# Order of the last corner's two DVE subtractions and the PE waits before that corner's matmuls

A Trainium2 kernel in raw Bass, reviewed for correctness before it was run.

## The reference

~~~python
import jax, jax.numpy as jnp
from jax import lax
import numpy as np
D_MODEL = 1024
BATCH = 1
SEQ = 256
DEPTH = 1
MEM_LEN = 256
MOBA_HEADS = D_MODEL // 128
MOBA_HEAD_DIM = 64
MOBA_WIDTH = MOBA_HEADS * MOBA_HEAD_DIM
MOBA_BLOCK = 256
MOBA_TOPK = 3
MOBA_Q_CHUNK = 32
GLA_HEADS = 4
GLA_VAL_DIM = (D_MODEL // 2) // GLA_HEADS
GLA_KEY_DIM = GLA_VAL_DIM // 2
GLA_K_WIDTH = GLA_HEADS * GLA_KEY_DIM
GLA_V_WIDTH = GLA_HEADS * GLA_VAL_DIM
GLA_GATE_RANK = 16
GLA_GATE_TEMP = 16.0
GLA_CHUNK = 64
MIX_WIDTH = MOBA_WIDTH + GLA_V_WIDTH
IN_SPLITS = (MOBA_WIDTH, MOBA_WIDTH, MOBA_WIDTH, GLA_K_WIDTH, GLA_K_WIDTH, GLA_V_WIDTH, GLA_V_WIDTH, GLA_GATE_RANK)
IN_WIDTH = 3 * MOBA_WIDTH + 2 * GLA_K_WIDTH + 2 * GLA_V_WIDTH + GLA_GATE_RANK
XATTN_HEADS = 4
XATTN_HEAD_DIM = D_MODEL // XATTN_HEADS
D_FF = 4 * D_MODEL
LN_EPS = 1e-5
RMS_EPS = 1e-6
DEEPNORM_ALPHA = (2.0 * DEPTH) ** 0.25
DEEPNORM_BETA = (8.0 * DEPTH) ** -0.25
kernel_name = "hymba_moba_gla_deepnorm_layer"
def _heads(t, n_heads):
    b, s, _ = t.shape
    return t.reshape(b, s, n_heads, -1).transpose(0, 2, 1, 3)
def _merge(t):
    b, h, s, d = t.shape
    return t.transpose(0, 2, 1, 3).reshape(b, s, h * d)
def _layer_norm(x, g, b):
    xf = x.astype(jnp.float32)
    mu = jnp.mean(xf, axis=-1, keepdims=True)
    var = jnp.mean(jnp.square(xf - mu), axis=-1, keepdims=True)
    return ((xf - mu) * lax.rsqrt(var + LN_EPS) * g + b).astype(x.dtype)
def _alibi_slopes(n_heads):
    return 2.0 ** (-8.0 * jnp.arange(1, n_heads + 1, dtype=jnp.float32) / n_heads)
def _moba(q, k, v):
    B, H, S, dh = q.shape
    s_pad = -(-S // MOBA_BLOCK) * MOBA_BLOCK
    pad = [(0, 0), (0, 0), (0, s_pad - S), (0, 0)]
    q, k, v = jnp.pad(q, pad), jnp.pad(k, pad), jnp.pad(v, pad)
    nb = s_pad // MOBA_BLOCK
    topk = min(MOBA_TOPK, nb)
    scale = dh ** -0.5
    slopes = _alibi_slopes(H)
    kb = k.reshape(B, H, nb, MOBA_BLOCK, dh)
    vb = v.reshape(B, H, nb, MOBA_BLOCK, dh)
    kmean = jnp.mean(kb.astype(jnp.float32), axis=3)
    gate = jnp.einsum('bhsd,bhnd->bhsn', q.astype(jnp.float32), kmean)
    qblk = jnp.arange(s_pad) // MOBA_BLOCK
    past = jnp.arange(nb)[None, :] < qblk[:, None]
    gate = jnp.where(past, gate, -jnp.inf)
    gval, gidx = lax.top_k(gate, topk)
    gvalid = jnp.isfinite(gval)
    bi = jnp.arange(B)[:, None, None, None]
    hi = jnp.arange(H)[None, :, None, None]
    blk_off = jnp.arange(MOBA_BLOCK)
    def chunk(c):
        t0 = c * MOBA_Q_CHUNK
        qc = lax.dynamic_slice_in_dim(q, t0, MOBA_Q_CHUNK, axis=2)
        idx = lax.dynamic_slice_in_dim(gidx, t0, MOBA_Q_CHUNK, axis=2)
        valid = lax.dynamic_slice_in_dim(gvalid, t0, MOBA_Q_CHUNK, axis=2)
        tpos = t0 + jnp.arange(MOBA_Q_CHUNK)
        blk = t0 // MOBA_BLOCK
        k_own = lax.dynamic_index_in_dim(kb, blk, axis=2, keepdims=False)
        v_own = lax.dynamic_index_in_dim(vb, blk, axis=2, keepdims=False)
        dist_own = tpos[:, None] - (blk * MOBA_BLOCK + blk_off)[None, :]
        s_own = jnp.einsum('bhqd,bhkd->bhqk', qc, k_own).astype(jnp.float32) * scale
        s_own = s_own - slopes[:, None, None] * dist_own.astype(jnp.float32)
        s_own = jnp.where(dist_own >= 0, s_own, -jnp.inf)
        k_sel = kb[bi, hi, idx]
        v_sel = vb[bi, hi, idx]
        dist_sel = tpos[:, None, None] - (idx[..., None] * MOBA_BLOCK + blk_off)
        s_sel = jnp.einsum('bhqd,bhqjkd->bhqjk', qc, k_sel).astype(jnp.float32) * scale
        s_sel = s_sel - slopes[None, :, None, None, None] * dist_sel.astype(jnp.float32)
        s_sel = jnp.where(valid[..., None], s_sel, -jnp.inf)
        s_all = jnp.concatenate([s_own, s_sel.reshape(B, H, MOBA_Q_CHUNK, topk * MOBA_BLOCK)], axis=-1)
        p = jax.nn.softmax(s_all, axis=-1).astype(v.dtype)
        p_own = p[..., :MOBA_BLOCK]
        p_sel = p[..., MOBA_BLOCK:].reshape(B, H, MOBA_Q_CHUNK, topk, MOBA_BLOCK)
        o = jnp.einsum('bhqk,bhkd->bhqd', p_own, v_own) + jnp.einsum('bhqjk,bhqjkd->bhqd', p_sel, v_sel)
        return o
    out = lax.map(chunk, jnp.arange(s_pad // MOBA_Q_CHUNK))
    out = out.transpose(1, 2, 0, 3, 4).reshape(B, H, s_pad, dh)
    return out[:, :, :S].astype(q.dtype)
def _gla(q, k, v, log_a):
    B, H, S, dk = q.shape
    dv = v.shape[-1]
    C = GLA_CHUNK
    n = S // C
    def to_chunks(t):
        return t.astype(jnp.float32).reshape(B, H, n, C, t.shape[-1]).transpose(2, 0, 1, 3, 4)
    xs = (to_chunks(q * (dk ** -0.5)), to_chunks(k), to_chunks(v), to_chunks(log_a))
    causal = jnp.tril(jnp.ones((C, C), dtype=bool))
    def step(state, inp):
        qc, kc, vc, gc = inp
        b = jnp.cumsum(gc, axis=2)
        o_inter = jnp.einsum('bhtd,bhde->bhte', qc * jnp.exp(b), state)
        diff = b[:, :, :, None, :] - b[:, :, None, :, :]
        decay = jnp.exp(jnp.where(causal[:, :, None], diff, -jnp.inf))
        attn = jnp.einsum('bhtd,bhsd,bhtsd->bhts', qc, kc, decay)
        o_intra = jnp.einsum('bhts,bhse->bhte', attn, vc)
        b_last = b[:, :, -1:, :]
        new_state = jnp.exp(b_last[:, :, 0, :])[..., None] * state + jnp.einsum('bhsd,bhse->bhde', kc * jnp.exp(b_last - b), vc)
        return new_state, o_inter + o_intra
    init = jnp.zeros((B, H, dk, dv), jnp.float32)
    _, out = lax.scan(step, init, xs)
    return out.transpose(1, 2, 0, 3, 4).reshape(B, H, S, dv)
def _hybrid_mixer(h, w_in, w_gate_up, b_gate, gla_norm_g, w_mix_o):
    proj = h @ w_in
    cuts = np.cumsum(IN_SPLITS)[:-1].tolist()
    qa, ka, va, qg, kg, vg, rg, glr = jnp.split(proj, cuts, axis=-1)
    moba_o = _merge(_moba(_heads(qa, MOBA_HEADS), _heads(ka, MOBA_HEADS), _heads(va, MOBA_HEADS)))
    log_a = jax.nn.log_sigmoid((glr @ w_gate_up + b_gate).astype(jnp.float32)) / GLA_GATE_TEMP
    o = _gla(_heads(qg, GLA_HEADS), _heads(kg, GLA_HEADS), _heads(vg, GLA_HEADS), _heads(log_a, GLA_HEADS))
    o = o * lax.rsqrt(jnp.mean(jnp.square(o), axis=-1, keepdims=True) + RMS_EPS) * gla_norm_g
    gla_o = (_merge(o) * jax.nn.silu(rg.astype(jnp.float32))).astype(h.dtype)
    mix = jnp.concatenate([moba_o, gla_o], axis=-1)
    return mix @ w_mix_o
def _mem_xattn(h, mem, w_xq, w_xkv, w_xo):
    q = _heads(h @ w_xq, XATTN_HEADS)
    k, v = jnp.split(mem @ w_xkv, 2, axis=-1)
    k, v = _heads(k, XATTN_HEADS), _heads(v, XATTN_HEADS)
    s = jnp.einsum('bhsd,bhmd->bhsm', q, k).astype(jnp.float32) * (XATTN_HEAD_DIM ** -0.5)
    p = jax.nn.softmax(s, axis=-1).astype(v.dtype)
    return _merge(jnp.einsum('bhsm,bhmd->bhsd', p, v)) @ w_xo
def _sq_relu_mlp(h, w_ff1, w_ff2):
    return jnp.square(jax.nn.relu(h @ w_ff1)) @ w_ff2
def setup_inputs(seed: int = 0) -> dict:
    key = jax.random.key(seed)
    ks = jax.random.split(key, 32)
    f32 = jnp.float32
    def nrm(k, shape, fan_in, gain=1.0):
        return jax.random.normal(k, shape, f32) * (gain * fan_in ** -0.5)
    L = DEPTH
    b = DEEPNORM_BETA
    in_gains = (1.0, 1.0, b, 1.0, 1.0, b, 1.0, 1.0)
    pieces = [nrm(ks[10 + i], (L, D_MODEL, w), D_MODEL, g) for i, (w, g) in enumerate(zip(IN_SPLITS, in_gains))]
    w_in = jnp.concatenate(pieces, axis=-1)
    xkv = jnp.concatenate([nrm(ks[20], (L, D_MODEL, D_MODEL), D_MODEL), nrm(ks[21], (L, D_MODEL, D_MODEL), D_MODEL, b)], axis=-1)
    return {
        "x": jax.random.normal(ks[0], (BATCH, SEQ, D_MODEL), f32),
        "mem": jax.random.normal(ks[1], (BATCH, MEM_LEN, D_MODEL), f32),
        "w_in": w_in,
        "w_gate_up": nrm(ks[2], (L, GLA_GATE_RANK, GLA_K_WIDTH), GLA_GATE_RANK),
        "b_gate": 0.1 * jax.random.normal(ks[3], (L, GLA_K_WIDTH), f32),
        "gla_norm_g": 1.0 + 0.02 * jax.random.normal(ks[4], (L, GLA_VAL_DIM), f32),
        "w_mix_o": nrm(ks[5], (L, MIX_WIDTH, D_MODEL), MIX_WIDTH, b),
        "ln1_g": 1.0 + 0.02 * jax.random.normal(ks[6], (L, D_MODEL), f32),
        "ln1_b": 0.02 * jax.random.normal(ks[7], (L, D_MODEL), f32),
        "w_xq": nrm(ks[8], (L, D_MODEL, D_MODEL), D_MODEL),
        "w_xkv": xkv,
        "w_xo": nrm(ks[9], (L, D_MODEL, D_MODEL), D_MODEL, b),
        "ln2_g": 1.0 + 0.02 * jax.random.normal(ks[22], (L, D_MODEL), f32),
        "ln2_b": 0.02 * jax.random.normal(ks[23], (L, D_MODEL), f32),
        "w_ff1": nrm(ks[24], (L, D_MODEL, D_FF), D_MODEL, b),
        "w_ff2": nrm(ks[25], (L, D_FF, D_MODEL), D_FF, b),
        "ln3_g": 1.0 + 0.02 * jax.random.normal(ks[26], (L, D_MODEL), f32),
        "ln3_b": 0.02 * jax.random.normal(ks[27], (L, D_MODEL), f32),
    }
def reference(x, mem, w_in, w_gate_up, b_gate, gla_norm_g, w_mix_o, ln1_g, ln1_b, w_xq, w_xkv, w_xo, ln2_g, ln2_b, w_ff1, w_ff2, ln3_g, ln3_b):
    for l in range(DEPTH):
        mix = _hybrid_mixer(x, w_in[l], w_gate_up[l], b_gate[l], gla_norm_g[l], w_mix_o[l])
        x = _layer_norm(DEEPNORM_ALPHA * x + mix, ln1_g[l], ln1_b[l])
        xa = _mem_xattn(x, mem, w_xq[l], w_xkv[l], w_xo[l])
        x = _layer_norm(DEEPNORM_ALPHA * x + xa, ln2_g[l], ln2_b[l])
        ff = _sq_relu_mlp(x, w_ff1[l], w_ff2[l])
        x = _layer_norm(DEEPNORM_ALPHA * x + ff, ln3_g[l], ln3_b[l])
    return x
_drawn_inputs = setup_inputs
def setup_inputs(seed=0):
    import zlib
    import numpy as np
    out = dict(_drawn_inputs(seed))
    spreads = {}
    factors = {'w_gate_up': 2.839,
     'b_gate': 7.089,
     'gla_norm_g': 25.296,
     'ln1_g': 2.716,
     'ln1_b': 2.861,
     'ln2_g': 7.664,
     'ln2_b': 7.863,
     'ln3_g': 7.821,
     'ln3_b': 8.73}
    for name, (base, spread) in spreads.items():
        noise = np.random.default_rng([zlib.crc32(name.encode()), seed]).standard_normal(out[name].shape)
        drawn = base * np.exp(spread * noise) if base else spread * noise
        out[name] = __import__('jax').numpy.asarray(drawn.astype(out[name].dtype))
    for name, factor in factors.items():
        out[name] = (out[name] * factor).astype(out[name].dtype)
    return out
~~~

## The kernel before

This version passed the check below.

Parts that the change does not touch are left out, as marked.

~~~python
from contextlib import ExitStack
import numpy as np
import concourse.bass as bass
from concourse import mybir
D = 1024
S = 256
P = 128
HA, DA = 8, 64
HG, DK, DV = 4, 64, 128
CHUNK = 64
RANK = 16
HX, DX = 4, 256
F = 4 * D
GATE_TEMP = 16.0
LN_EPS, RMS_EPS = 1e-5, 1e-6
ALPHA = 2.0 ** 0.25
QA, KA, VA, QG, KG, VG, RG, GL = 0, 512, 1024, 1536, 1792, 2048, 2560, 3072
LEVELS = [64, 32, 16, 8, 4, 2, 1]
SLOPES = [2.0 ** (-8.0 * (h + 1) / HA) for h in range(HA)]
MASKED = -1e36
C_ID, C_DIST, C_MASK = 0, P, P + 3 * P
N_CONST = C_MASK + len(LEVELS) * P
WARM_UP = [512, 512, 128]
PAIRS = 16
A21, A11, A22, A12 = range(4)
KINDS = "SSSSSSSSSSSSSSSL"
S_PAIRS = [q for q in range(PAIRS) if KINDS[q] == "S"]
S_A = {"A11": 0, "A22": 1, "A12": 2, "S3": 3, "S1": 4, "S2": 5, "S4": 6}
N_RAW_A = {"S": 3, "L": 4}
N_A = {"S": 7, "L": 4}
RAW_B = {"B11": 0, "B22": 1, "B21": 2, "B12": 3, "T3": 3}
SUM_B = {"T2": 4, "T1": 5, "T4": 6}
S_PRODUCTS = {"P1": ("A11", "B11"), "P2": ("A12", "B21"), "P3": ("S4", "B22"), "P4": ("A22", "T4"),
              "P5": ("S1", "T1"), "P6": ("S2", "T2"), "P7": ("S3", "T3")}
P_BANK = {"P1": 0, "P2": 3, "P3": 2, "P4": 1, "P5": 4, "P6": 5, "P7": 6}
UP_BANK = [7, 6]
ORDER = ["P1", "P2", "P7", "P3", "P5", "P6", "P4"]
FIRST_ORDER = ["P1", "P2", "P4", "P5", "P6", "P7", "P3"]
SEED_ORDER = ["P4", "P2", "P5", "P3"]
LAST_ORDER = ["P1", "P2", "P3", "P6", "P5", "P7", "P4"]
LAST_S = S_PAIRS[-1]
LAST_CUT = 832
OUT_PIECES = [(1, 0, 512), (0, 0, 512), (0, 512, LAST_CUT), (0, LAST_CUT, 1024)]
# ... lines 44 to 58 left out
CHUNKS = [
# ... lines 60 to 67 left out
N_FRONT = len(CHUNKS)
C_FF1_0 = N_FRONT
MEM_CHUNK = 6
def unit(chunk, half):
    return 1 + 2 * chunk + half + (chunk >= MEM_CHUNK) + (chunk >= C_FF1_0)
MEM_UNIT = unit(MEM_CHUNK, 0) - 1
FIRST_DOWN_UNIT = unit(C_FF1_0, 0) - 1
RAW = 4
POOL_UNITS = [unit(12, 1), unit(C_FF1_0, 1)]
EARLY = 3
EARLY_LOADS = [(0, 1), (1, 2), (2, 3), (3, 4), (4, 5), (5, 6), (6, 8)]
EARLY_ROW = S + 512
EARLY_CUTS = [(0, 0, 1, 0, S), (0, 0, 1, S, S + 256), (0, 0, 1, S + 256, EARLY_ROW)]
# ... lines 81 to 83 left out
WGLR_BEHIND = 5
def early_count(k1, b):
    return 1 + [(cut[2], cut[4]) for cut in EARLY_CUTS].index((k1, b))
EARLY_LEAVES = [3, 6, 8]
def hi_count(u):
# ... lines 89 to 93 left out
FF_UNITS = [("up", 2), ("up", 3), ("down", 1)]
# ... lines 95 to 100 left out
FRONT_FILLS = (
# ... lines 102 to 117 left out
FILL = {}
for _name, _bank in FRONT_FILLS:
    FILL[_name] = (_bank, sum(b == _bank for b, _ in FILL.values()))
CHUNK_END = {0: "kg1", 1: "qa3", 2: "ka3", 3: "va1", 4: "vg1", 5: "rg1", 6: "xk11", 7: "xk31", 8: "xv01",
             10: "mo11", 11: "xv11", 12: "xq11", 13: "xq31", 15: "xo11", C_FF1_0: "hid1"}
ROWS_END = {9: 1, 14: 2}
def build(nc, x, lead, memT, w_in, w_glr, w_gate_up, b_gate, gla_norm_g, w_mix_o, ln1_g, ln1_b, w_xq, w_xkv,
          w_xo, ln2_g, ln2_b, w_ff1, w_ff2, ln3_g, ln3_b, consts, out):
    f32, f32r, i32 = mybir.dt.float32, mybir.dt.float32r, mybir.dt.int32
    ALU, ACT, AX = mybir.AluOpType, mybir.ActivationFunctionType, mybir.AxisListType
# ... lines 128 to 130 left out
    with ctx:
        def sb(name, shape, dt=f32):
            return ctx.enter_context(nc.sbuf_tensor(name, shape, dt))
        def sem(name):
            return ctx.enter_context(nc.semaphore(name))
# ... lines 136 to 142 left out
        X = sb("X", [P, 2, D])
# ... lines 144 to 167 left out
        with ExitStack() as first:
            const = first.enter_context(nc.sbuf_tensor("const", [P, N_CONST], f32))
            probs = first.enter_context(nc.sbuf_tensor("probs", [P, HA * 384], f32))
            probsT = first.enter_context(nc.sbuf_tensor("probsT", [P, HA * 384], f32))
            qk = first.enter_context(nc.sbuf_tensor("qk", [P, 2048], f32))
            values = first.enter_context(nc.sbuf_tensor("values", [P, 2048], f32))
            gla = first.enter_context(nc.sbuf_tensor("gla", [P, 2560], f32))
            att = first.enter_context(nc.sbuf_tensor("att", [P, 1536], f32))
            reset = first.enter_context(nc.sbuf_tensor("reset", [P, 512], f32))
            qkdiag = first.enter_context(nc.sbuf_tensor("qkdiag", [P, 512], f32))
# ... lines 178 to 230 left out
        first_product = emptied[:, 0, :]
        first_and_sixth, with_fifth, with_seventh = [sums_w[:, n * 512:(n + 1) * 512] for n in range(1, 4)]
        rows_difference = with_seventh
        lev_q = [v[:, :].rearrange("p (a r s) -> p a r s", a=4, r=2) for v in (reset, qkdiag)]
        wglr_split = shared("probs", 0, 1024).rearrange("p (k n) -> p k n", k=8)
# ... lines 236 to 239 left out
        bank = [ctx.enter_context(nc.psum_tensor(f"bank{b}", [P, 512], f32)) for b in range(8)]
# ... lines 241 to 282 left out
        first_a_hi, first_a_lo = sem("first_a_hi"), sem("first_a_lo")
        pair_used, product_done, p1_copied, corner_done = map(sem, ("pair_used", "product_done", "p1_copied", "corner_done"))
        corner_full, corner_mid = sem("corner_full"), sem("corner_mid")
        corner_stats_done = sem("corner_stats_done")
        tail_subtracted = sem("tail_subtracted")
        shift_done, right_scaled = sem("shift_done"), sem("right_scaled")
        right_by_gamma, right_normed = sem("right_by_gamma"), sem("right_normed")
# ... lines 290 to 400 left out
        def _(pool):
# ... lines 402 to 455 left out
            def lo_half(u, half):
                cut = slice(half * 1024, (half + 1) * 1024)
                pool.wait_ge(hi_done, hi_count(u))
                pool.tensor_tensor(w_lo[:, 0, 1, cut], half_view(u)[:, cut], w_hi[:, 0, 1, cut].bitcast(f32),
                                   ALU.subtract).then_inc(pool_lo, 1)
            pool.wait_ge(half_done, 1)
# ... lines 462 to 869 left out
        def _(dve):
# ... lines 871 to 1239 left out
                                  down_hi[q % 2][:, 0:2048].bitcast(f32), ALU.subtract).then_inc(down_raw_lo, 1)
            def hidden_piece(q, n):
                return hidden[q % 2][:, n * P:(n + 1) * P]
            def s3_s1_sums(q):
                if q < 2:
                    wait_out(dve, "ht1")
                else:
                    dve.wait_ge(hidden_done, q - 1)
                    dve.wait_ge(a_lo, q - 1)
                v = hidden[q % 2]
                dve.tensor_tensor(v[:, 512:768].rearrange("p (m s) -> p m s", m=2),
                                  hidden_piece(q, 0).unsqueeze(1).to_broadcast([P, 2, P]),
                                  v[:, 128:384].rearrange("p (m s) -> p m s", m=2), ALU.subtract).then_inc(s3_s1_made, 1)
            def s2_sum(q):
                dve.wait_ge(s3_s1_made, q + 1)
                dve.tensor_tensor(hidden_piece(q, 6), hidden_piece(q, 1), hidden_piece(q, 5), ALU.subtract).then_inc(s2_made, 1)
            def s4_sum(q):
                dve.wait_ge(s2_made, q + 1)
                dve.tensor_tensor(hidden_piece(q, 7), hidden_piece(q, 3), hidden_piece(q, 6), ALU.subtract).then_inc(asum_made, 1)
            def wsum_low(q):
                if KINDS[q] != "S":
                    return
                r = s_rank(q)
                dve.wait_ge(wsum_hi, r + 1)
                dve.tensor_tensor(down_lo[q % 2][:, 2048:3584], sums_w[:, 0:1536],
                                  down_hi[q % 2][:, 2048:3584].bitcast(f32), ALU.subtract).then_inc(wsum_lo, 1)
            def add_halves(p):
                dve.wait_ge(up_free, 2 * (p - 2) + 2)
                v = emptied_by[p % 2]
                dve.tensor_tensor(v[:, :, 0:S], v[:, :, 0:S], v[:, :, S:2 * S], ALU.add)\
                    .then_inc(halves_added, 1)
            def hidden_low(p):
                first, width = 512 - N_RAW_A[KINDS[p]] * P, N_A[KINDS[p]] * P
                dve.wait_ge(a_hi, p + 1)
                dve.tensor_tensor(blocks[p % 3][:, 896:896 + width], hidden[p % 2][:, first:first + width],
                                  blocks[p % 3][:, 0:width].bitcast(f32), ALU.subtract).then_inc(a_lo, 1)
            def first_up_low(half):
                dve.wait_ge(up_hi, 1)
                cut = slice(half * 1024, (half + 1) * 1024)
                i = dve.tensor_tensor(w_lo[:, 1, 0, cut], half_view(ff_unit("up", 2))[:, cut],
                                      w_hi[:, 1, 0, cut].bitcast(f32), ALU.subtract)
                if half == 1:
                    i.then_inc(up_lo, 1)
                else:
                    i.then_inc(first_half_lo, 1)
            down_low(0)
            wsum_low(0)
            lo_half(C_FF1_0, 0)
            def first_pieces_low():
                dve.wait_ge(first_a_hi, 1)
                dve.tensor_tensor(blocks[0][:, 896:1280], hidden[0][:, 128:512], blocks[0][:, 0:384].bitcast(f32),
                                  ALU.subtract).then_inc(first_a_lo, 1)
            def first_sums_low():
                dve.wait_ge(a_hi, 1)
                dve.tensor_tensor(blocks[0][:, 1280:1792], hidden[0][:, 512:1024], blocks[0][:, 384:896].bitcast(f32),
                                  ALU.subtract).then_inc(a_lo, 1)
            def first_square(t):
                wait_out(dve, f"hid{t}")
                v = emptied[:, t]
                dve.tensor_tensor(v, v, v, ALU.mult).then_inc(sq_done, 1)
            layer_norm(1, 0, front_banks(0, "xo"))
            half_stats(1, 1, 0, front_banks(1, "xo"))
            xpose(4, "yt00")
            half_stats(1, 1, 1, front_banks(1, "xo"))
            normalize(1, 1, front_banks(1, "xo"))
            first_up_low(0)
            xpose(6, "yt10")
            xpose(7, "yt11")
            dve.wait_ge(first_half_lo, 1)
            first_up_low(1)
            first_square(0)
            wait_full(dve, "cpv3")
            dve.tensor_tensor(rows_difference, X[:, 1, 0:512], X[:, 0, 0:512], ALU.subtract).then_inc(difference_made, 1)
            t2_sum(1)
            up_low(3)
            t1_t4_sums(1)
            first_square(1)
            down_low(1)
            s3_s1_sums(0)
            s3_s1_sums(1)
            first_pieces_low()
            s2_sum(0)
            s2_sum(1)
            s4_sum(0)
            s4_sum(1)
            first_sums_low()
            add_halves(2)
            hidden_low(1)
            wsum_low(1)
            for q in range(1, LAST_S):
                up_low(q + 3)
                s3_s1_sums(q + 1)
                t2_sum(q + 1)
                s2_sum(q + 1)
                t1_t4_sums(q + 1)
                s4_sum(q + 1)
                down_low(q + 1)
                hidden_low(q + 1)
                if q < LAST_S - 1:
                    wsum_low(q + 1)
                    add_halves(q + 2)
            add_halves(LAST_S + 1)
            wsum_low(LAST_S)
            def product(name):
                dve.wait_ge(product_done, LAST_ORDER.index(name) + 1)
                return bank[P_BANK[name]][:, :]
            hidden_low(LAST_S + 1)
            b = product("P2")
            dve.wait_ge(p1_copied, 1)
            dve.tensor_tensor(b, b, first_product, ALU.add).then_inc(corner_done, 1)
            link(dve.tensor_tensor(first_and_sixth, product("P6"), first_product, ALU.add))
            link(dve.tensor_tensor(with_fifth, product("P5"), first_and_sixth, ALU.add))
            b = product("P3")
            dve.tensor_tensor(b, b, with_fifth, ALU.add).then_inc(corner_done, 1)
            link(dve.tensor_tensor(with_seventh, product("P7"), first_and_sixth, ALU.add))
            dve.tensor_tensor(bank[P_BANK["P7"]][:, :], product("P5"), with_seventh, ALU.add).then_inc(corner_done, 1)
            first_stats = stats[:, 0, :, :, :].rearrange("p t c k -> p (t c k)")[:, 0:18]
            second_stats = stats[:, 2, 1, :, :].rearrange("p c k -> p (c k)")
            def corner_stats(n, dst, src):
                dve.wait_ge(corner_full, n + 1)
                dve.bn_stats(dst, src).then_inc(corner_stats_done, 1)
            def mean_and_variance(t, src, done):
                dve.wait_ge(corner_stats_done, done)
                link(dve.bn_aggr(mv[:, 2, t, :], src))
                dve.tensor_scalar(vareps[:, 2, t, :], mv[:, 2, t, 1:2], LN_EPS, None, ALU.add).then_inc(var_done, 1)
            def centred(t, a, b, name):
                v = bank[P_BANK[name]][:, a % 512:a % 512 + b - a]
                dve.scalar_tensor_tensor(v, v, mv[:, 2, t, 0:1], ln3_rows[:, a:b],
                                         ALU.subtract, ALU.mult).then_inc(corner_mid, 1)
            def scaled(n, t, a, b, name):
                dve.wait_ge(rstd_done, 6 - t)
                dve.wait_ge(corner_mid, n)
                dve.scalar_tensor_tensor(X[:, t, a:b], bank[P_BANK[name]][:, a % 512:a % 512 + b - a], rstd[:, 2, t, :],
                                         ln3_rows[:, D + a:D + b], ALU.mult, ALU.add).then_inc(ln_done, 1)
            corner_stats(0, second_stats[:, 6:12], bank[P_BANK["P2"]][:, :])
            corner_stats(1, second_stats[:, 0:6], bank[P_BANK["P3"]][:, :])
            mean_and_variance(1, second_stats, 2)
            dve.wait_ge(ln_in[2], 32)
            centred(1, 0, 512, "P3")
            b, cut = product("P4"), LAST_CUT - 512
            dve.tensor_tensor(bank[P_BANK["P6"]][:, cut:512], with_seventh[:, cut:512], b[:, cut:512],
                              ALU.subtract).then_inc(tail_subtracted, 1)
            dve.wait_ge(tail_subtracted, 1)
            dve.tensor_tensor(b[:, 0:cut], with_seventh[:, 0:cut], b[:, 0:cut], ALU.subtract).then_inc(corner_done, 1)
            scaled(1, 1, 0, 512, "P3")
            corner_stats(2, first_stats[:, 0:6], bank[P_BANK["P7"]][:, :])
            corner_stats(3, first_stats[:, 6:12], bank[P_BANK["P4"]][:, 0:cut])
            corner_stats(4, first_stats[:, 12:18], bank[P_BANK["P6"]][:, cut:512])
            mean_and_variance(0, first_stats, 5)
            centred(0, 0, 512, "P7")
            centred(0, 512, LAST_CUT, "P4")
            scaled(2, 0, 0, 512, "P7")
            centred(0, LAST_CUT, 1024, "P6")
            scaled(3, 0, 512, LAST_CUT, "P4")
            scaled(4, 0, LAST_CUT, 1024, "P6")
        @block.tensor
        def _(pe):
            def begin(name):
                b, before = FILL[name]
                if before:
                    pe.wait_ge(bank_free[b], before)
                return bank[b]
            def full(name):
                return bank_full[FILL[name][0]]
            def three(dst, stat, mov, start, stop, on=False):
                pe.matmul(dst, stat[0], mov[0], start=start, stop=False, skip_group_check=on)
                pe.matmul(dst, stat[0], mov[1], start=False, stop=False, skip_group_check=on)
                return pe.matmul(dst, stat[1], mov[0], start=False, stop=stop, skip_group_check=on)
            def turn(dst, src, first):
                return pe.matmul(dst, src, ident, start=first, stop=True, is_transpose=True, skip_group_check=True)
            def weight(c, k, a, b):
                return [w[:, c % 2, k // 4, (k % 4) * 512 + a:(k % 4) * 512 + b] for w in (w_hi, w_lo)]
            def weight_rows(c, k, a, b):
                return [w[:, c % 2, k // 2, (k % 2) * 1024 + a:(k % 2) * 1024 + b] for w in (w_hi, w_lo)]
            A, B = (actA_hi, actA_lo), (actB_hi, actB_lo)
            def tokens(c, t, src, name, between={}):
                b = begin(name)
                for k in range(8):
                    if t == 0 and k % 4 == 0:
                        wait_lo(pe, unit(c, k // 4))
                    if k in between:
                        between[k]()
                    i = three(b[:, :], [a[:, k, t * P:(t + 1) * P] for a in src], weight(c, k, 0, 512), k == 0, k == 7)
                i.then_inc(full(name), 1)
            def rows(c, part, src, names, base, seeds, between={}):
                for t in range(2):
                    for n in range(2):
                        b = bank[FILL[names[2 * t + n]][0]]
                        if part == 0:
                            pe.wait_ge(seeded, seeds + 2 * t + n + 1)
                        for k in range(4):
                            if t == 0 and n == 0 and k % 2 == 0:
                                wait_lo(pe, unit(c, k // 2))
                            if (2 * t + n, k) in between:
                                between[2 * t + n, k]()
                            i = three(b[:, :], [a[:, base + k, t * P:(t + 1) * P] for a in src],
                                      weight_rows(c, k, n * 512, (n + 1) * 512), False, part == 1 and k == 3, on=True)
                        if part == 1:
                            i.then_inc(full(names[2 * t + n]), 1)
                        elif t == 1 and n == 1:
                            i.then_inc(rows_used, 1)
            ones = nc.const_aps.tensor(1.0, (P, 512), f32)
            for n in WARM_UP:
                pe.matmul(bank[7][:, 0:n], ones[:, 0:P], ones[:, 0:n], start=True, stop=True)
            def wait_hi(u):
                pe.wait_ge(hi_done, hi_count(u))
            def high(c, dst, k, m, act=actA):
                pe.matmul(dst[:, :].rearrange("p (h s) -> p h s", h=2), weight(c, k, m * P, (m + 1) * P)[0],
                          act[:, :, k, :], start=k == 0, stop=False, skip_group_check=True)
            def low(c, dst, k, m, act=actA):
                return pe.matmul(dst[:, S:2 * S], weight(c, k, m * P, (m + 1) * P)[1], act[:, 0, k, :],
                                 start=False, stop=k == 7, skip_group_check=True)
            first_names = ["qg0", "qg1", "kg0", "kg1"]
            banks = [begin(name) for name in first_names]
            b = begin("glr")
            def low_rank(a):
                pe.wait_ge(wglr_lo, 1)
                pe.wait_ge(early_lo, early_count(a + 4, S))
                for k in range(a, a + 4):
                    pe.matmul(b[:, 0:S], wglr_split[:, k, :], actA_hi[:, k, :], start=k == 0, stop=False)
                    i = pe.matmul(b[:, 0:S], wglr_split[:, k, :], actA_lo[:, k, :], start=False, stop=k == 7)
                if a == 4:
                    i.then_inc(full("glr"), 1)
            pe.wait_ge(first_x_hi, 1)
            for m in range(4):
                if m % 2 == 0:
                    pe.wait_ge(early_hi, early_count(1, EARLY_ROW if m else S + 256) - 1)
                pe.matmul(banks[m][:, 0:S], weight(0, 0, m * P, (m + 1) * P)[0], actA_hi[:, 0, :],
                          start=True, stop=False, skip_group_check=True)
            pe.wait_ge(early_lo, early_count(1, S))
            for m in range(4):
                pe.matmul(banks[m][:, S:2 * S], weight(0, 0, m * P, (m + 1) * P)[0], actA_lo[:, 0, :],
                          start=False, stop=False, skip_group_check=True)
            for k in range(8):
                if k >= 6:
                    low_rank(4 * k - 24)
                if k > 0:
                    pe.wait_ge(early_lo, early_count(k + 1 if k < 6 else 8, S))
                    pe.wait_ge(early_hi, early_count(k + 1, EARLY_ROW) - 1)
                    for m in range(4):
                        high(0, banks[m], k, m)
                pe.wait_ge(early_lo, early_count(k + 1, EARLY_ROW))
                for m in range(4):
                    i = low(0, banks[m], k, m)
                    if k == 7:
                        i.then_inc(full(first_names[m]), 1)
            qa = [f"qa{m}" for m in range(4)]
            banks = []
            def queries(half):
                wait_hi(unit(1, half))
                for k in range(4 * half, 4 * half + 4):
                    for m in range(4):
                        if k == 0:
                            banks.append(begin(qa[m]))
                        high(1, banks[m], k, m)
                wait_lo(pe, unit(1, half))
                for k in range(4 * half, 4 * half + 4):
                    for m in range(4):
                        i = low(1, banks[m], k, m)
                        if k == 7:
                            i.then_inc(full(qa[m]), 1)
            queries(0)
            b = begin("z")
            wait_out(pe, "glr")
            pe.wait_ge(wgu_lo, 1)
            for f in range(2):
                i = pe.matmul(b[:, f * S:(f + 1) * S], wgu_split[:, f * P:(f + 1) * P], glrT[:], start=True, stop=True)
            i.then_inc(full("z"), 1)
            queries(1)
            def two_blocks(c, m, names, act=actA, ready=None):
                for n, name in enumerate(names):
                    b = begin(name)
                    for k in range(8):
                        if m + n == 0 and k % 4 == 0:
                            wait_hi(unit(c, k // 4))
                            if ready is not None:
                                ready(k // 4)
                        high(c, b, k, m + n, act)
                for n, name in enumerate(names):
                    for k in range(8):
                        if m + n == 0 and k % 4 == 0:
                            wait_lo(pe, unit(c, k // 4))
                        i = low(c, bank[FILL[name][0]], k, m + n, act)
                    i.then_inc(full(name), 1)
# ... lines 1524 to 1659 left out
                        i = three(b[:, t * S:(t + 1) * S],
                                  [q[:, 2 * h + d, t * P:(t + 1) * P] for q in (cq_hi, cq_lo)],
                                  [k[:, d, :] for k in keys(h)], d == 0, d == 1)
                i.then_inc(full(f"cs{h}"), 1)
            def ctranspose(h):
                b = begin(f"cpt{h}")
                pe.wait_ge(cprob_done, 2 * h + 2)
                for m in range(2):
                    for t in range(2):
                        i = pe.transpose(b[:, m * S + t * P:m * S + (t + 1) * P], cprobs[:, h, t, m * P:(m + 1) * P], ident)
                i.then_inc(full(f"cpt{h}"), 1)
            def cvalues(h):
                b = begin(f"cpv{h}")
                wait_out(pe, f"cpt{h}")
                for d in range(2):
                    for m in range(2):
                        k, at = 4 + 2 * (h // 2) + m, h % 2 * DX + d * P
                        i = three(b[:, d * S:(d + 1) * S],
                                  [v[:, at:at + P] for v in (mem_hi_pieces[k], mem_lo_pieces[k])],
                                  [p[:, h, m, :] for p in (cprobsT_hi, cprobsT_lo)], m == 0, m == 1)
                i.then_inc(full(f"cpv{h}"), 1)
            def normed(name):
                return lambda c: [wait_out(pe, f"{name}{t}{c}") for t in range(2)]
            two_blocks(12, 0, ["xq00", "xq01"], ready=normed("xt"))
            two_blocks(12, 2, ["xq10", "xq11"])
            pe.wait_ge(mem_lo, 4)
            cscore(0)
            two_blocks(13, 0, ["xq20", "xq21"])
            cscore(1)
            ctranspose(0)
            two_blocks(13, 2, ["xq30", "xq31"])
            cscore(2)
            ctranspose(1)
            pe.wait_ge(mem_lo, 6)
            wait_out(pe, "xv10")
            wait_out(pe, "xv11")
            cvalues(0)
            cscore(3)
            cvalues(1)
            ctranspose(2)
            xo = ["xo00", "xo01", "xo10", "xo11"]
            def heads_2_3():
                cvalues(2)
                ctranspose(3)
            rows(14, 0, B, xo, 0, 4, between={
                (0, 0): lambda: wait_out(pe, "cpv0"), (0, 2): lambda: wait_out(pe, "cpv1"),
                (1, 0): heads_2_3, (2, 0): lambda: cvalues(3)})
            wait_out(pe, "cpv2")
            wait_out(pe, "cpv3")
            rows(15, 1, B, xo, 4, 4, between={(3, 2): lambda: transpose_x(1, 0, "yt", [0]), (3, 3): lambda: transpose_x(1, 0, "yt", [1])})
            wait_out(pe, "yt00")
            tokens(C_FF1_0, 0, A, "hid0", between={4: lambda: pe.wait_ge(yT_lo, 1), 6: lambda: transpose_x(1, 1, "yt")})
            wait_out(pe, "yt10")
            tokens(C_FF1_0, 1, A, "hid1", between={4: lambda: wait_out(pe, "yt11")})
            def transpose_hidden(t):
                b = begin(f"ht{t}")
                pe.wait_ge(sq_done, t + 1)
                for m in range(4):
                    i = turn(b[:, m * P:(m + 1) * P], emptied[:, t, m * P:(m + 1) * P], m == 0)
                i.then_inc(full(f"ht{t}"), 1)
            def up_block(p, m, between=None):
                n = 2 * (p - 2) + m
                b = bank[UP_BANK[n] if n < 2 else 7]
                if n < 2:
                    wait_out(pe, ("yt11", "yt10")[n])
                else:
                    pe.wait_ge(up_free, 1 if n == 2 else n)
                hi, lo = (v[:, 1, p % 2, :].rearrange("p (k n) -> p k n", k=8) for v in (w_hi, w_lo))
                for k in range(8):
                    if m == 0 and k == 0:
                        pe.wait_ge(up_hi, p - 1)
                    pe.matmul(b[:, :].rearrange("p (h s) -> p h s", h=2), hi[:, k, m * P:(m + 1) * P], actA[:, :, k, :],
                              start=k == 0, stop=False, skip_group_check=True)
                if between is not None:
                    between()
                for k in range(8):
                    if m == 0 and k == 0:
                        pe.wait_ge(up_lo, p - 1)
                    i = pe.matmul(b[:, S:2 * S], lo[:, k, m * P:(m + 1) * P], actA_hi[:, k, :],
                                  start=False, stop=k == 7, skip_group_check=True)
                i.then_inc(up_full, 1)
            def operands(q, a, b):
                at = S_A[a]
                if q == 0 and a.startswith("A"):
                    pe.wait_ge(first_a_lo, 1)
                else:
                    pe.wait_ge(a_lo, q + 1)
                if b in RAW_B:
                    pe.wait_ge(down_raw_lo, q + 1)
                    at_b = RAW_B[b]
                else:
                    pe.wait_ge(wsum_lo, s_rank(q) + 1)
                    at_b = SUM_B[b]
                cut_a, cut_b = slice(at * P, (at + 1) * P), slice(at_b * 512, (at_b + 1) * 512)
                return ([blocks[q % 3][:, cut_a], blocks[q % 3][:, 896:1792][:, cut_a]],
                        [v[q % 2][:, cut_b] for v in (down_hi, down_lo)])
            def multiply(q, names):
                first = q == S_PAIRS[0]
                for name in names:
                    a, b = S_PRODUCTS[name]
                    stat, mov = operands(q, a, b)
                    if first and name in SEED_ORDER:
                        pe.wait_ge(seeded, 8 + SEED_ORDER.index(name) + 1)
                    fresh = first and name in ("P1", "P6", "P7")
                    if fresh and name == "P7":
                        pe.wait_ge(up_free, 2)
                    elif fresh:
                        wait_out(pe, "hid0" if name == "P1" else "ht1")
                    i = three(bank[P_BANK[name]][:, :], stat, mov, fresh, False, on=True)
                    if q == LAST_S:
                        i.then_inc(product_done, 1)
                if q < LAST_S and name == (FIRST_ORDER if first else ORDER)[-1]:
                    i.then_inc(pair_used, 1)
            up_block(2, 0, between=lambda: transpose_hidden(0))
            transpose_hidden(1)
            up_block(2, 1)
            multiply(0, FIRST_ORDER)
            for q in range(1, LAST_S - 1):
                up_block(q + 2, 0)
                multiply(q, ORDER[:4])
                up_block(q + 2, 1)
                multiply(q, ORDER[4:])
            up_block(LAST_S + 1, 0)
            multiply(LAST_S - 1, LAST_ORDER[:3])
            up_block(LAST_S + 1, 1)
            multiply(LAST_S - 1, LAST_ORDER[3:5])
            multiply(LAST_S, LAST_ORDER[:5])
            for q in (LAST_S - 1, LAST_S):
                multiply(q, ["P7"])
            def corner(n):
                name, t, c = [("P2", 1, 1), ("P3", 1, 0), ("P7", 0, 0), ("P4", 0, 1)][n]
                pe.wait_ge(corner_done, n + 1)
                pe.wait_ge(a_lo, PAIRS)
                pe.wait_ge(up_lo, PAIRS - 1)
                a = blocks[(PAIRS - 1) % 3]
                homes = [(bank[P_BANK[name]][:, :], 0, 512)]
                if n == 3:
                    homes = [(bank[P_BANK["P4"]][:, 0:LAST_CUT - 512], 0, LAST_CUT - 512),
                             (bank[P_BANK["P6"]][:, LAST_CUT - 512:512], LAST_CUT - 512, 512)]
                for home, c0, c1 in homes:
                    for m in range(2):
                        block_at = (2 * m + t) * P
                        mov = [v[:, 1, 0, m * 1024 + c * 512 + c0:m * 1024 + c * 512 + c1] for v in (w_hi, w_lo)]
                        i = three(home, [a[:, at0 + block_at:at0 + block_at + P] for at0 in (0, 896)],
                                  mov, False, m == 1, on=True)
                    i.then_inc(corner_full, 1)
            corner(0)
            corner(1)
            for q in (LAST_S - 1, LAST_S):
                multiply(q, ["P4"])
            corner(2)
            corner(3)
def kernel(**inputs):
    import concourse.bacc as bacc
    from concourse.bass_utils import run_bass_kernel_spmd
    names = ["x", "lead", "memT", "w_in", "w_glr", "w_gate_up", "b_gate", "gla_norm_g", "w_mix_o", "ln1_g", "ln1_b",
             "w_xq", "w_xkv", "w_xo", "ln2_g", "ln2_b", "w_ff1", "w_ff2", "ln3_g", "ln3_b"]
    laid = {n: np.asarray(a)[0] for n, a in inputs.items()}
    laid["b_gate"] = laid["b_gate"].reshape(2, P).T
    laid["memT"] = laid["mem"].T
    lead = np.concatenate([laid["x"].T, laid["w_in"][:, QG:QG + 512]], axis=1)
    laid["lead"] = lead.reshape(8, P, EARLY_ROW).transpose(1, 0, 2).reshape(P, 8 * EARLY_ROW)
    laid["w_glr"] = laid["w_in"][:, GL:GL + RANK].reshape(8, P, RANK).transpose(1, 0, 2).reshape(P, 8 * RANK)
    w1, w2 = laid["w_ff1"], laid["w_ff2"]
    first = w1[:, 0:512].reshape(2, 4, P, 512).transpose(0, 2, 1, 3).reshape(2, P, 2048)
    rest = w1[:, 512:].reshape(8, P, PAIRS - 2, 256).transpose(2, 1, 0, 3).reshape(PAIRS - 2, P, 2048)
    laid["w_ff1"] = np.concatenate([first, rest], axis=0)
    down = w2.reshape(PAIRS, 2, P, 2, 512).transpose(0, 2, 1, 3, 4)
    pieces = np.stack([down[:, :, 0, 1], down[:, :, 1, 0], down[:, :, 1, 1], down[:, :, 0, 0]], axis=2)
    pieces[PAIRS - 1] = down[PAIRS - 1].reshape(P, 4, 512)
    laid["w_ff2"] = pieces.reshape(PAIRS, P, 2048)
    arrays = {f"in_{n}": np.ascontiguousarray(laid[n]) for n in names}
    arrays["in_consts"] = shape_constants()
    nc = bacc.Bacc("TRN2", target_bir_lowering=False, num_devices=1)
    args = {n: nc.dram_tensor(f"in_{n}", arrays[f"in_{n}"].shape, mybir.dt.float32, kind="ExternalInput").ap()
            for n in names + ["consts"]}
    out = nc.dram_tensor("out", (S, D), mybir.dt.float32, kind="ExternalOutput").ap()
    build(nc, out=out, **args)
    result = run_bass_kernel_spmd(nc, [arrays], core_ids=[0]).results[0]["out"]
    return result.reshape(1, S, D)
~~~

## The change

The change shortens the tail of the kernel by letting the last corner's matmuls start sooner. DVE now finishes the wide part of the P4 corner first and signals `corner_done`. It then moves the narrow tail into the P6 bank and signals `tail_subtracted`. PE waits for `tail_subtracted` only before the matmuls of the P6 piece, so the wait between the two DVE subtractions is dropped.

~~~diff
--- before.py
+++ after.py
@@ -1376,12 +1376,11 @@
             mean_and_variance(1, second_stats, 2)
             dve.wait_ge(ln_in[2], 32)
             centred(1, 0, 512, "P3")
             b, cut = product("P4"), LAST_CUT - 512
+            dve.tensor_tensor(b[:, 0:cut], with_seventh[:, 0:cut], b[:, 0:cut], ALU.subtract).then_inc(corner_done, 1)
             dve.tensor_tensor(bank[P_BANK["P6"]][:, cut:512], with_seventh[:, cut:512], b[:, cut:512],
                               ALU.subtract).then_inc(tail_subtracted, 1)
-            dve.wait_ge(tail_subtracted, 1)
-            dve.tensor_tensor(b[:, 0:cut], with_seventh[:, 0:cut], b[:, 0:cut], ALU.subtract).then_inc(corner_done, 1)
             scaled(1, 1, 0, 512, "P3")
             corner_stats(2, first_stats[:, 0:6], bank[P_BANK["P7"]][:, :])
             corner_stats(3, first_stats[:, 6:12], bank[P_BANK["P4"]][:, 0:cut])
             corner_stats(4, first_stats[:, 12:18], bank[P_BANK["P6"]][:, cut:512])
@@ -1796,8 +1795,10 @@
                 if n == 3:
                     homes = [(bank[P_BANK["P4"]][:, 0:LAST_CUT - 512], 0, LAST_CUT - 512),
                              (bank[P_BANK["P6"]][:, LAST_CUT - 512:512], LAST_CUT - 512, 512)]
                 for home, c0, c1 in homes:
+                    if c0:
+                        pe.wait_ge(tail_subtracted, 1)
                     for m in range(2):
                         block_at = (2 * m + t) * P
                         mov = [v[:, 1, 0, m * 1024 + c * 512 + c0:m * 1024 + c * 512 + c1] for v in (w_hi, w_lo)]
                         i = three(home, [a[:, at0 + block_at:at0 + block_at + P] for at0 in (0, 896)],
~~~

## The check

The check is the build for the chip, then a run in the instruction-level simulator with its race detector on. The run must end, and the outputs must be finite and agree with the reference within bounds. The ways it can end:

A. it passes
B. a data race: two accesses to the same memory (SBUF, PSUM or DRAM) that nothing orders, a PSUM bank conflict among them
C. a semaphore race: a wait that different increments can meet, or an increment or clear that is not ordered with a wait and can change what the wait sees
D. deadlock or hang: instructions wait on each other for ever, whether the build finds the cycle, the simulator stops, or the run times out
E. NaN or inf turns up in an output or on the way
F. wrong values: finite, but they differ from the reference by more than the check allows
G. a read of memory that was never written or still holds another tile's data, or an access out of bounds
H. the build refuses the kernel: no space, an operand or instruction that the hardware rules do not allow, or a check of the builder such as low-precision accumulation
I. the chip stops the program with an error

## The review, before the run

The edit touches bank 1 (`P_BANK["P4"]`), bank 5 (`P_BANK["P6"]`), `corner_done` and `tail_subtracted`. `LAST_CUT` is 832, so `cut` is 320. The wide piece is columns 0:320 and the tail is columns 320:512.

**Bank 1, least trusted.** DVE first runs `dve.tensor_tensor(b[:, 0:cut], ...)`, which raises `corner_done` to 4. The next DVE instruction reads `b[:, cut:512]`, also in bank 1, and writes bank 5.

On PE, `corner(3)` passes `pe.wait_ge(corner_done, n + 1)` at 4. It then issues six matmuls into `bank[P_BANK["P4"]][:, 0:LAST_CUT - 512]`, which is bank 1 on all 128 partitions. The new `pe.wait_ge(tail_subtracted, 1)` sits under `if c0:`. It comes only before the second home, after those six matmuls are issued.

Nothing therefore orders DVE's read of bank 1 columns 320:512 against PE's writes to bank 1 columns 0:320. The bytes are disjoint, but the Trainium skill's PSUM page says a TensorE write and a VectorE read in the same bank and quadrant collide even at disjoint columns. It says to guard by bank.

In the old order the tail read came first. `dve.wait_ge(tail_subtracted, 1)` then preceded the instruction that raised `corner_done`, so both DVE accesses to bank 1 had completed before PE entered it.

**Can timing hide it?** After the last P4 product PE still runs `corner(2)` in bank 6, six matmuls of 512 columns, about 1.3 µs at the warm rate if they are single-pass. DVE has `corner_stats(1, ...)`, the aggregate and `centred(1, 0, 512, "P3")` to finish before its subtractions. Those take roughly 1.7 µs from the end of `corner(1)`, and the two subtractions then take roughly 0.45 and 0.3 µs. Both engines reach bank 1 at nearly the same moment. The reorder gains time only when PE is already waiting on `corner_done`, and then PE starts exactly while the tail is being read. Even a lucky schedule gives no ordering by semaphore.

The kernel itself treats banks this way. The tail was given a home in bank 5 so that DVE can take statistics of bank 1 while PE writes the other piece.

**Bank 5.** DVE writes the tail, and PE accumulates onto it after `tail_subtracted` reaches 1. `corner_stats(4, ...)` then waits for `corner_full` at 5. This is ordered. The older P6 product is read by the linked `first_and_sixth` operation beforehand.

**Counts.** `corner_done` still rises four times, in the order P2, P3, P7, P4, against waits of 1 to 4. `tail_subtracted` rises once and is waited for once. `corner_full` rises five times, against `corner_stats` waits of 1 to 5. No count is ambiguous.

**Deadlock.** The tail subtraction needs only the P4 product and the linked `with_seventh`. It precedes every DVE wait that depends on `corner(3)`. No cycle appears.

**Same-engine order.** The two subtractions touch disjoint columns of bank 1, and both only read `with_seventh`. Dropping the DVE wait creates no byte hazard between them.

**Operands.** Each subtraction has one SBUF input and one PSUM input with fp32 output, as before. Shapes are unchanged.

**Numerics.** The arithmetic is the same. The matmuls still accumulate with `start=False` onto columns that earlier products wrote.

The remaining doubt is whether the race detector judges PSUM by bank or by byte. By byte, the version would pass.

Chances: A 14%, B 80%, C 1%, D 1%, E 0.5%, F 1.5%, G 0.5%, H 0.5%, I 1%.

Forecast: B

## The result

The version failed with a data race.

~~~text
PsumBankConflict: PSUM bank conflict (core 0): PE WRITE(bank1) and the earlier DVE READ(bank1) both use PSUM bank 1, partitions 0-31, and nothing orders them: the earlier instruction is DVE instruction #440 and engine PE is only synchronized with DVE instructions through #439. Two engines may not access one 2048-byte PSUM bank within the same 32-partition quadrant at the same time, reads included and whether or not their bytes overlap (here partitions 0-127 on DVE and 0-127 on PE): the bank is one single-ported RAM per partition and the hardware does not arbitrate. On trn2 the NEFF runs to completion and NRT reports TRAINIUM_NC_ERROR_TYPE_PSUM_COLLISION (NRT_EXEC_COMPLETED_WITH_ERR, code 1004), a colliding read can return corrupted data and a colliding Activation or DVE write is mostly dropped; measured for every pairing of a PE write, an Activation read or write and a DVE read or write in one block, clean across quadrants and across banks. Order the two with a semaphore wait, or put them on different banks. (neuron-cc's scheduler fences such pairs, in a pass concourse does not run; Tile serializes the accesses to each PSUM bank.)
Prior Instruction I-2092 : DVE TensorTensor out=[dt.float32@bank5_set+320:[[512, 128], [1, 192]]] in=[dt.float32@probs_set+1856:[[3072, 128], [1, 192]], dt.float32@bank1_set+320:[[512, 128], [1, 192]]] op=AluOpType.subtract  update:S[tail_subtracted]++1
Current Instruction I-4661 :  PE Matmult wait:S[up_lo]>=15 out=[dt.float32@bank1_set:[[512, 128], [1, 320]]] in=[dt.float32r@w_hi_set+4608:[[8192, 128], [1, 320]], dt.float32r@actB_set:[[4096, 128], [1, 128]]] start_tensor_calc=False stop_tensor_calc=False tile_size=(128, 128) tile_position=(0, 0) 
~~~

## The repair

A later version passed the same check. Against the failing version:

~~~diff
--- before.py
+++ after.py
@@ -1371,21 +1371,21 @@
                 dve.wait_ge(corner_mid, n)
                 dve.scalar_tensor_tensor(X[:, t, a:b], bank[P_BANK[name]][:, a % 512:a % 512 + b - a], rstd[:, 2, t, :],
                                          ln3_rows[:, D + a:D + b], ALU.mult, ALU.add).then_inc(ln_done, 1)
             corner_stats(0, second_stats[:, 6:12], bank[P_BANK["P2"]][:, :])
             corner_stats(1, second_stats[:, 0:6], bank[P_BANK["P3"]][:, :])
             mean_and_variance(1, second_stats, 2)
             dve.wait_ge(ln_in[2], 32)
             centred(1, 0, 512, "P3")
             b, cut = product("P4"), LAST_CUT - 512
-            dve.tensor_tensor(b[:, 0:cut], with_seventh[:, 0:cut], b[:, 0:cut], ALU.subtract).then_inc(corner_done, 1)
             dve.tensor_tensor(bank[P_BANK["P6"]][:, cut:512], with_seventh[:, cut:512], b[:, cut:512],
                               ALU.subtract).then_inc(tail_subtracted, 1)
+            dve.tensor_tensor(b[:, 0:cut], with_seventh[:, 0:cut], b[:, 0:cut], ALU.subtract).then_inc(corner_done, 1)
             scaled(1, 1, 0, 512, "P3")
             corner_stats(2, first_stats[:, 0:6], bank[P_BANK["P7"]][:, :])
             corner_stats(3, first_stats[:, 6:12], bank[P_BANK["P4"]][:, 0:cut])
             corner_stats(4, first_stats[:, 12:18], bank[P_BANK["P6"]][:, cut:512])
             mean_and_variance(0, first_stats, 5)
             centred(0, 0, 512, "P7")
             centred(0, 512, LAST_CUT, "P4")
             scaled(2, 0, 0, 512, "P7")
             centred(0, LAST_CUT, 1024, "P6")
@@ -1789,21 +1789,20 @@
                 name, t, c = [("P2", 1, 1), ("P3", 1, 0), ("P7", 0, 0), ("P4", 0, 1)][n]
                 pe.wait_ge(corner_done, n + 1)
                 pe.wait_ge(a_lo, PAIRS)
                 pe.wait_ge(up_lo, PAIRS - 1)
                 a = blocks[(PAIRS - 1) % 3]
                 homes = [(bank[P_BANK[name]][:, :], 0, 512)]
                 if n == 3:
                     homes = [(bank[P_BANK["P4"]][:, 0:LAST_CUT - 512], 0, LAST_CUT - 512),
                              (bank[P_BANK["P6"]][:, LAST_CUT - 512:512], LAST_CUT - 512, 512)]
+                    pe.wait_ge(tail_subtracted, 1)
                 for home, c0, c1 in homes:
-                    if c0:
-                        pe.wait_ge(tail_subtracted, 1)
                     for m in range(2):
                         block_at = (2 * m + t) * P
                         mov = [v[:, 1, 0, m * 1024 + c * 512 + c0:m * 1024 + c * 512 + c1] for v in (w_hi, w_lo)]
                         i = three(home, [a[:, at0 + block_at:at0 + block_at + P] for at0 in (0, 896)],
                                   mov, False, m == 1, on=True)
                     i.then_inc(corner_full, 1)
             corner(0)
             corner(1)
             for q in (LAST_S - 1, LAST_S):
~~~

## Which parts matter

Each of these was run through the same check:

- only the part of the repair at lines 1380 to 1383 (from `dve.tensor_tensor(b[:, 0:cut], with_seventh[:, 0:cut], b[:, 0:cut], AL`) of the failing version: passed the check
- only the part of the repair at lines 1798 to 1800 (from `for home, c0, c1 in homes:`) of the failing version: passed the check

## Why

The fault lies in the new order of the two DVE subtractions, together with the place of PE's new wait. `cut` is 832 - 512 = 320.

In the failing version DVE first runs `dve.tensor_tensor(b[:, 0:cut], with_seventh[:, 0:cut], b[:, 0:cut], ALU.subtract).then_inc(corner_done, 1)`. This is the fourth increment of `corner_done`. Only afterwards does DVE read `b[:, cut:512]`, columns 320 to 511 of the same bank 1, to write the tail into bank 5. That second instruction raises `tail_subtracted`.

PE enters `corner(3)` through `pe.wait_ge(corner_done, n + 1)`, which is a wait for 4. The wide subtraction meets it, so PE knows that DVE is done through this one and no further. The wait for `tail_subtracted` stands under `if c0:`. For the first home `c0` is 0, so PE passes it by and issues six matmuls into `bank[P_BANK["P4"]][:, 0:LAST_CUT - 512]`, which is bank 1 on all partitions. Nothing orders them after the tail's read of bank 1.

The message says the same. The prior instruction writes `bank5_set+320` and reads `bank1_set+320`, 192 columns wide; it is DVE #440. PE "is only synchronized with DVE instructions through #439", the wide subtraction. The PE instruction writes the first 320 columns of bank 1. Its moving operand is `w_hi_set+4608`, which is 4096 for `w_hi[:, 1, 0]` plus 512 for `c` = 1, with `m` = 0 and `c0` = 0. It also carries `wait:S[up_lo]>=15`, the last of the waits at the head of `corner`. It is therefore the first matmul of the first home. The columns are disjoint, but the rule is per bank and quadrant.

The repair has two parts, and each alone passed the check.

The DVE part puts the tail subtraction ahead of the wide one. The fourth increment of `corner_done` then comes from the later of the two DVE instructions, so PE's existing wait covers both accesses to bank 1. The old `dve.wait_ge(tail_subtracted, 1)` between them does not come back, and the check passes without it. For bank 1 the check did not need that line.

The PE part moves `pe.wait_ge(tail_subtracted, 1)` ahead of the loop over homes. With DVE still in the wide-then-tail order, PE waits for #440 as well before the first `corner(3)` matmul writes bank 1.

Both are cures. Each makes both subtractions' accesses to bank 1 precede the first `corner(3)` matmul there; neither hides the pair from the detector. Either is enough, so in the full repair one of them is redundant for this conflict. Both also give up the overlap that the edit opened, since PE now starts the first home only after both subtractions.

The evidence does not settle three things. No timings are shown, so what the overlap was worth, and whether the final version is faster than the one before the change, is unknown. Dropping `tail_subtracted` altogether under the tail-first order was not run. The output shows one fault; since each part passed alone, no further fault that the check would find outlives either part.

## On a chip

Yes, it can do harm on a chip if the two instructions overlap in time. The Trainium skill's PSUM page reports that a TensorE write against a VectorE read in one bank and quadrant raises `PSUM_COLLISION` (status 1004) even at disjoint columns, and that a colliding read mostly returns wrong data; here that could corrupt the tail copied to bank 5, and through the layer norm statistics the 128 output rows of `t` = 0. No chip run of this kernel is shown, so how often the overlap would occur is not known.

## The review in hindsight

The review was right, in letter and in place. The deciding step was to treat bank 1 as one resource: "Nothing therefore orders DVE's read of bank 1 columns 320:512 against PE's writes to bank 1 columns 0:320." It saw that `if c0:` skips the wait for the first home and that the fourth `corner_done` increment now comes before the second DVE read.

One remark on the old version is true but names more than the check needed. The review says that `dve.wait_ge(tail_subtracted, 1)` "then preceded the instruction that raised `corner_done`", which it did. The run of the DVE part alone shows that the tail-first order passes the check without that wait, with PE still waiting for `tail_subtracted` before the bank 5 piece.

The microsecond estimates were not needed. The detector's complaint is that nothing orders the pair, and the review itself noted that a lucky schedule would give no ordering by semaphore.

## What to carry to other kernels

When a change reorders two instructions on one engine and only one raises the semaphore another engine waits on, check what the other instruction still does after that increment. For PSUM, list every read and write by bank and quadrant, not by column: a read of the untouched columns of a bank still needs ordering against a PE write there. Check whether the signal comes from that engine's last access to the bank, or whether the other engine waits on that access before its first write; here a repair of either kind alone passed the check. Check separately the waits on anything the earlier instruction wrote elsewhere, as the tail in bank 5 here.
